# Attention value path: half of the key tiles moved from full-precision matmuls to split hi/lo F32R products

A Trainium2 kernel in Tile, reviewed for correctness before it was run.

## The reference

~~~python
import jax, jax.numpy as jnp
from jax import lax
import numpy as np
D_MODEL = 1024
BATCH = 1
SEQ = 512
DEPTH = 2
GRID_W = 64
CTX_LEN = 256
N_MIXERS = 2
N_POOL_GROUPS = 4
POOL_WINDOWS = (2, 4, 8, 16)
POOL_GROUP_DIM = D_MODEL // N_POOL_GROUPS
HEAD_DIM = 128
N_Q_HEADS = D_MODEL // HEAD_DIM
N_KV_HEADS = 2
Q_PER_KV = N_Q_HEADS // N_KV_HEADS
QKV_DIM = (N_Q_HEADS + 2 * N_KV_HEADS) * HEAD_DIM
ROPE_THETA = 10000.0
Q_BLOCK = 128
D_FF = 4 * D_MODEL
N_MOD = 6
EPS = 1e-6
N_POOL_LAYERS = (DEPTH + 1) // 2
N_ATTN_LAYERS = DEPTH // 2
kernel_name = 'hybrid_pool_attn_dit_block'
def rms_norm(x, g):
    xf = x.astype(jnp.float32)
    y = xf * lax.rsqrt(jnp.mean(xf * xf, axis=-1, keepdims=True) + EPS)
    return (y * g.astype(jnp.float32)).astype(x.dtype)
def ada_mods(cond, w, b):
    m = (jax.nn.silu(cond) @ w + b)[..., None, :]
    return jnp.split(m, N_MOD, axis=-1)
def modulate(h, shift, scale):
    return h * (1.0 + scale) + shift
def pool_mixer(h, w_pool, pool_scale):
    B, L, D = h.shape
    t = jnp.arange(L)
    hf = h.astype(jnp.float32)
    cs = jnp.concatenate([jnp.zeros((B, 1, D), jnp.float32), jnp.cumsum(hf, axis=1)], axis=1)
    outs = []
    for g, w in enumerate(POOL_WINDOWS):
        sl = slice(g * POOL_GROUP_DIM, (g + 1) * POOL_GROUP_DIM)
        lo = jnp.clip(t - w // 2, 0, L)
        hi = jnp.clip(t + w - w // 2, 0, L)
        csg = cs[..., sl]
        cnt = (hi - lo).astype(jnp.float32)[:, None]
        mean = (jnp.take(csg, hi, axis=1) - jnp.take(csg, lo, axis=1)) / cnt
        diff = (mean - hf[..., sl]).astype(h.dtype)
        outs.append(diff @ w_pool[g])
    return jnp.concatenate(outs, axis=-1) * pool_scale
def axial_rope_tables(L):
    rows = L // GRID_W
    row = jnp.broadcast_to(jnp.arange(rows)[:, None], (rows, GRID_W)).reshape(L).astype(jnp.float32)
    col = jnp.broadcast_to(jnp.arange(GRID_W)[None, :], (rows, GRID_W)).reshape(L).astype(jnp.float32)
    half = HEAD_DIM // 2
    inv_freq = jnp.power(jnp.float32(ROPE_THETA), -jnp.arange(0, half, 2, dtype=jnp.float32) / half)
    ang_r = row[:, None] * inv_freq
    ang_c = col[:, None] * inv_freq
    return (jnp.cos(ang_r)[:, None, :], jnp.sin(ang_r)[:, None, :],
            jnp.cos(ang_c)[:, None, :], jnp.sin(ang_c)[:, None, :])
def _rotate(x, cos, sin):
    x1, x2 = jnp.split(x, 2, axis=-1)
    return jnp.concatenate([x1 * cos - x2 * sin, x2 * cos + x1 * sin], axis=-1)
def apply_axial_rope(x, tables):
    cr, sr, cc, sc = tables
    xf = x.astype(jnp.float32)
    half = HEAD_DIM // 2
    out = jnp.concatenate([_rotate(xf[..., :half], cr, sr), _rotate(xf[..., half:], cc, sc)], axis=-1)
    return out.astype(x.dtype)
def qkv_project(h, w_qkv, g_q, g_k):
    B, L, _ = h.shape
    qkv = h @ w_qkv
    q = qkv[..., :N_Q_HEADS * HEAD_DIM].reshape(B, L, N_Q_HEADS, HEAD_DIM)
    k = qkv[..., N_Q_HEADS * HEAD_DIM:(N_Q_HEADS + N_KV_HEADS) * HEAD_DIM].reshape(B, L, N_KV_HEADS, HEAD_DIM)
    v = qkv[..., (N_Q_HEADS + N_KV_HEADS) * HEAD_DIM:].reshape(B, L, N_KV_HEADS, HEAD_DIM)
    return rms_norm(q, g_q), rms_norm(k, g_k), v
def attend(q, k, v):
    s = jnp.einsum('bqhgd,bkhd->bhgqk', q, k).astype(jnp.float32) * (HEAD_DIM ** -0.5)
    p = jax.nn.softmax(s, axis=-1).astype(v.dtype)
    return jnp.einsum('bhgqk,bkhd->bqhgd', p, v)
def attention_mixer(h_lat, h_ctx, w_qkv, g_q, g_k, w_o, need_ctx_out):
    B, L, D = h_lat.shape
    C = h_ctx.shape[1]
    tables = axial_rope_tables(L)
    q_l, k_l, v_l = qkv_project(h_lat, w_qkv, g_q, g_k)
    q_l = apply_axial_rope(q_l, tables)
    k_l = apply_axial_rope(k_l, tables)
    q_c, k_c, v_c = qkv_project(h_ctx, w_qkv, g_q, g_k)
    k_all = jnp.concatenate([k_c, k_l], axis=1)
    v_all = jnp.concatenate([v_c, v_l], axis=1)
    nb = L // Q_BLOCK
    qb = q_l.reshape(B, nb, Q_BLOCK, N_KV_HEADS, Q_PER_KV, HEAD_DIM).transpose(1, 0, 2, 3, 4, 5)
    o_blocks = lax.map(lambda qblk: attend(qblk, k_all, v_all), qb)
    o_lat = o_blocks.transpose(1, 0, 2, 3, 4, 5).reshape(B, L, D) @ w_o
    o_ctx = None
    if need_ctx_out:
        qc = q_c.reshape(B, C, N_KV_HEADS, Q_PER_KV, HEAD_DIM)
        o_ctx = attend(qc, k_c, v_c).reshape(B, C, D) @ w_o
    return o_lat, o_ctx
def sq_relu_mlp(h, w_in, w_out):
    return jnp.square(jax.nn.relu(h @ w_in)) @ w_out
def setup_inputs(seed: int = 0) -> dict:
    key = jax.random.key(seed)
    ks = jax.random.split(key, 20)
    f32 = jnp.float32
    nrm = lambda k, shape: jax.random.normal(k, shape, f32)
    gain = lambda k, shape: 1.0 + 0.05 * nrm(k, shape)
    return {
        'x': nrm(ks[0], (BATCH, SEQ, D_MODEL)),
        'c': nrm(ks[1], (BATCH, D_MODEL)),
        'ctx': nrm(ks[2], (BATCH, CTX_LEN, D_MODEL)),
        'c_ctx': nrm(ks[3], (D_MODEL,)),
        'w_ada': nrm(ks[4], (DEPTH, D_MODEL, N_MOD * D_MODEL)) * (0.5 * D_MODEL ** -0.5),
        'b_ada': 0.01 * nrm(ks[5], (DEPTH, N_MOD * D_MODEL)),
        'g_mix_pre': gain(ks[6], (DEPTH, D_MODEL)),
        'g_mix_post': gain(ks[7], (DEPTH, D_MODEL)),
        'g_mlp_pre': gain(ks[8], (DEPTH, D_MODEL)),
        'g_mlp_post': gain(ks[9], (DEPTH, D_MODEL)),
        'w_pool': nrm(ks[10], (N_POOL_LAYERS, N_POOL_GROUPS, POOL_GROUP_DIM, POOL_GROUP_DIM)) * POOL_GROUP_DIM ** -0.5,
        'pool_scale': 1.0 + 0.1 * nrm(ks[11], (N_POOL_LAYERS, D_MODEL)),
        'w_qkv': nrm(ks[12], (N_ATTN_LAYERS, D_MODEL, QKV_DIM)) * D_MODEL ** -0.5,
        'g_q': gain(ks[13], (N_ATTN_LAYERS, HEAD_DIM)),
        'g_k': gain(ks[14], (N_ATTN_LAYERS, HEAD_DIM)),
        'w_o': nrm(ks[15], (N_ATTN_LAYERS, D_MODEL, D_MODEL)) * D_MODEL ** -0.5,
        'w_mlp_in': nrm(ks[16], (DEPTH, D_MODEL, D_FF)) * D_MODEL ** -0.5,
        'w_mlp_out': nrm(ks[17], (DEPTH, D_FF, D_MODEL)) * D_FF ** -0.5,
    }
def reference(x, c, ctx, c_ctx, w_ada, b_ada, g_mix_pre, g_mix_post, g_mlp_pre, g_mlp_post,
              w_pool, pool_scale, w_qkv, g_q, g_k, w_o, w_mlp_in, w_mlp_out):
    for i in range(DEPTH):
        last = i == DEPTH - 1
        j = i // N_MIXERS
        sh1, sc1, gt1, sh2, sc2, gt2 = ada_mods(c, w_ada[i], b_ada[i])
        csh1, csc1, cgt1, csh2, csc2, cgt2 = ada_mods(c_ctx, w_ada[i], b_ada[i])
        h_lat = modulate(rms_norm(x, g_mix_pre[i]), sh1, sc1)
        h_ctx = modulate(rms_norm(ctx, g_mix_pre[i]), csh1, csc1)
        if i % N_MIXERS == 0:
            y_lat = pool_mixer(h_lat, w_pool[j], pool_scale[j])
            y_ctx = None if last else pool_mixer(h_ctx, w_pool[j], pool_scale[j])
        else:
            y_lat, y_ctx = attention_mixer(h_lat, h_ctx, w_qkv[j], g_q[j], g_k[j], w_o[j], not last)
        x = x + gt1 * rms_norm(y_lat, g_mix_post[i])
        m_lat = sq_relu_mlp(modulate(rms_norm(x, g_mlp_pre[i]), sh2, sc2), w_mlp_in[i], w_mlp_out[i])
        x = x + gt2 * rms_norm(m_lat, g_mlp_post[i])
        if not last:
            ctx = ctx + cgt1 * rms_norm(y_ctx, g_mix_post[i])
            m_ctx = sq_relu_mlp(modulate(rms_norm(ctx, g_mlp_pre[i]), csh2, csc2), w_mlp_in[i], w_mlp_out[i])
            ctx = ctx + cgt2 * rms_norm(m_ctx, g_mlp_post[i])
    return x
_drawn_inputs = setup_inputs
def setup_inputs(seed=0):
    import zlib
    import numpy as np
    out = dict(_drawn_inputs(seed))
    spreads = {}
    factors = {'g_mix_pre': 3.306, 'g_mix_post': 2.891, 'g_mlp_post': 2.846, 'g_q': 8.0, 'g_k': 8.0}
    for name, (base, spread) in spreads.items():
        noise = np.random.default_rng([zlib.crc32(name.encode()), seed]).standard_normal(out[name].shape)
        drawn = base * np.exp(spread * noise) if base else spread * noise
        out[name] = __import__('jax').numpy.asarray(drawn.astype(out[name].dtype))
    for name, factor in factors.items():
        out[name] = (out[name] * factor).astype(out[name].dtype)
    return out
~~~

## The kernel before

This version passed the check below.

Parts that the change does not touch are left out, as marked.

~~~python
from contextlib import ExitStack
import numpy as np
import concourse.bass as bass
from concourse import mybir
from concourse._compat import with_exitstack
from concourse.masks import make_identity
F32 = mybir.dt.float32
F32R = mybir.dt.float32r
BF16 = mybir.dt.bfloat16
AF = mybir.ActivationFunctionType
ALU = mybir.AluOpType
AX = mybir.AxisListType
PSUM = bass.MemoryType.PSUM
P = 128
D = 1024
KT = D // P
LAT = 512
CTX = 256
TOK = LAT + CTX
NL = LAT // P
NT = TOK // P
FF = 4096
NG = FF // 256
HD = 128
NQ = 8
NKV = 2
EPS = 1e-6
HALO = 8
BW = P + 2 * HALO
SEGS = ((0, LAT), (LAT, CTX))
SH1, SC1, GT1, SH2, SC2, GT2 = range(6)
CONDITIONING = ((SC1, 0, 4), (SH1, 0, 4), (SC1, 2, 2), (SH1, 2, 2), (SC1, 3, 2), (SH1, 3, 2),
                (GT1, 0, 4), (GT1, 2, 4), (SC2, 0, 4), (SH2, 0, 4), (SC2, 2, 2), (SH2, 2, 2), (SC2, 3, 2), (SH2, 3, 2))
TC_OPTS = dict(schedule_with_timeline_sim=True)
# ... lines 35 to 43 left out
def backbone(ctx: ExitStack, tc, x, c, ctx_in, c_ctx, w_ada, b_ada, g_mix_pre, g_mix_post,
# ... lines 45 to 48 left out
    const = ctx.enter_context(tc.tile_pool(name="const", bufs=1))
    small = ctx.enter_context(tc.tile_pool(name="small", bufs=8))
    rawp = ctx.enter_context(tc.tile_pool(name="rawp", bufs=3, side="right"))
    tmp = ctx.enter_context(tc.tile_pool(name="tmp", bufs=3, side="right"))
    phase0 = ctx.enter_context(tc.tile_pool(name="phase0", bufs=1, side="right")).tile([P, 8], F32, name="phase0")
    held = [ExitStack(), ExitStack()]
    def residents(stack):
        pool = stack.enter_context(tc.tile_pool(name="residents", bufs=1, side="right"))
        return (pool.tile([P, NT, D], F32, name="xr"), pool.tile([P, 2, D], F32, name="gate"),
                pool.tile([P, D], BF16, name="junk"))
    xr, gate, junk = residents(held[0])
    psA = ctx.enter_context(tc.tile_pool(name="psA", bufs=2, space=PSUM))
    psB = ctx.enter_context(tc.tile_pool(name="psB", bufs=4, space=PSUM))
    spill = ctx.enter_context(tc.tile_pool(name="spill", bufs=1, space=bass.MemoryType.DRAM)).tile([P, NT, D], F32, name="spill")
    acc = const.tile([P, NT * D], F32, name="acc")
    ident = const.tile([P, P], F32, name="ident")
    cols = const.tile([P, 128], F32, name="cols")
    gpc = const.tile([P, 32], F32, name="gpc")
    cond = const.tile([P, KT, 32], F32, name="cond")
    sel = const.tile([P, 32], F32, name="sel")
    mods = [const.tile([P, 48, 2], F32, name=f"mods{i}") for i in range(2)]
    avec = [[const.tile([P, KT, 2], F32, name=f"avec{i}{s}") for s in range(2)] for i in range(2)]
    nhalf = const.tile([P, 4], F32, name="nhalf")
    grow = const.tile([P, 2, HD], F32, name="grow")
    ra = const.tile([P, 2 * KT * TOK], F32R, name="ra")
    rb = const.tile([P, 10240], F32R, name="rb")
    phase = ctx.enter_context(tc.tile_pool(name="phase", bufs=1)).tile([P, 40], F32, name="phase")
    rawe = ExitStack()
    pools = [rawe.enter_context(tc.tile_pool(name="rawe", bufs=4))]
    unit, pinned, uheld = [rb[:, 6144:10240]], [True], [ctx.enter_context(ExitStack())]
    def open_units():
        units = uheld[0].enter_context(tc.tile_pool(name="units", bufs=1)).tile([P, 2 * 4096], F32R, name="units")
# ... lines 81 to 85 left out
    def raw_load(src, pool=None):
        t = (pool or pools[0]).tile([P, 2048], F32, tag="raw", name="raw")
# ... lines 88 to 91 left out
    def work_tile():
        return tmp.tile([P, D], F32, tag="t", name="work")
    def sm_tile(tag):
        return small.tile([P, 8], F32, tag=tag, name=tag, bufs=2 if tag == "gc" else 8)
# ... lines 96 to 108 left out
    HALVES, THIRDS = ((0, 512), (512, 512)), ((0, 512), (512, 256), (768, 256))
    class Ring:
        def __init__(self, slots, halves=False):
            self.slots, self.n, self.halves = slots, 0, halves
        def load(self, src, width, pin=False, wait=None):
            return self.place(raw_load(src, rawp), width, wait, pin)
        def place(self, raw, width, wait=None, pin=False):
            s = self.slots[self.n % len(self.slots)]
            self.n += 1
            hi, lo = s[:, 0:2048], s[:, 2048:4096]
            if wait is None and self.halves:
                split_halves(raw, hi, lo, pin)
            elif wait is None:
# ... lines 122 to 148 left out
    onesr = const.tile([P, 2], F32R, name="onesr")
# ... lines 150 to 173 left out
    pp = psB.tile([P, 512], F32, tag="b", name="pp")
# ... lines 175 to 182 left out
    def ada_mm(i, m, j, w=2):
        ps = psB.tile([P, 512], F32, tag="b", name="psada")
# ... lines 185 to 191 left out
        rows = raw[:, 0, :] if w > 2 else small.tile([P, 256], F32, tag="rows", name="rows", bufs=3)
# ... lines 193 to 218 left out
    def ada_sum(i, m, j, nc_, part):
        raw = raw_load(w_ada[i, m, j]).rearrange("p (k n) -> p k n", n=256)
        rows = []
        for c in range(nc_):
            r = small.tile([P, 256], F32, tag="rows", name="rows", bufs=3)
# ... lines 224 to 234 left out
    def ada_fin(i, m, parts, nc_):
        n = 4 * nc_
        ps = psB.tile([P, 512], F32, tag="b", name="psada")
# ... lines 238 to 253 left out
    def gate_rows(i, m, ci, halves=(0, 1)):
        gc = gate_cols(i, m, ci, *((4 * halves[0], 4 * halves[-1] + 4)))
        for h in halves:
            ps = psB.tile([P, 512], F32, tag="b", name="psg")
# ... lines 258 to 261 left out
    def gate_diag(i, m, ci, to=None):
        to = ci if to is None else to
        gc = gate_cols(i, m, ci)
        gh = small.tile([P, 2, KT], F32R, tag="gh", name="gh", bufs=2)
        ve.tensor_copy(gh[:, 0, :], gc)
        ve.tensor_tensor(out=gh[:, 1, :], in0=gc, in1=gh[:, 0, :], op=ALU.subtract)
        dg = [tmp.tile([P, KT, P], F32R, tag="t", name="diag") for _ in range(2)]
# ... lines 269 to 271 left out
        for h in range(2):
            ps = psB.tile([P, 512], F32, tag="b", name="psg")
# ... lines 274 to 276 left out
    slot = [0] * NL + [1] * (NT - NL)
    def gated(t, dst, src, n0, n1, pool=False):
        return (gp if pool else ve).tensor_tensor(out=dst[:, n0:n1], in0=src, in1=gate[:, slot[t], n0:n1], op=ALU.mult)
    def residual(t, y, n0=0, n1=D):
# ... lines 281 to 284 left out
    def modulated_pair(t, i, s, hi, lo, works, wide, fine, on_act):
# ... lines 286 to 289 left out
        for q in range(4):
            if not wide:
                ps = psB.tile([P, 2, 256], F32, tag="b", name="psx")
            elif q % 2 == 0:
                both = psA.tile([P, 4, 256], F32, tag="a", name="psx")
# ... lines 295 to 321 left out
    def turn0(t, q):
        ps = psB.tile([P, 2, 256], F32, tag="b", name="psx")
# ... lines 324 to 328 left out
    def mod0(t, q, on_act=(True, False)):
# ... lines 330 to 340 left out
        hi, lo = (z.rearrange("p k (h q n) -> p k q h n", h=2, n=P)[:, ks, t // 2] for z in (hH, hL))
        sc.copy(hi, h)
        ve.tensor_tensor(out=lo, in0=h, in1=hi, op=ALU.subtract)
    gflat = gate.rearrange("p a n -> p (a n)")
# ... lines 345 to 350 left out
    def mean_mm(k, narrow):
        g = k // 2
        if narrow:
            ps = [psB.tile([P, 512], F32, tag="b", name="psm") for _ in range(2)]
        else:
            both = psA.tile([P, 2, 512], F32, tag="a", name="psm")
            ps = [both[:, q, :] for q in range(2)]
        means[k] = ps
        for q, n in ((0, NL), (1, NT - NL)):
            for i in range(n):
                v = 0 if i == 0 else (1 if i == n - 1 else 2)
                lo = max(i * P - HALO, 0)
                hi = min((i + 1) * P + HALO, n * P)
                c0 = lo - (i * P - HALO)
                te.matmul(ps[q][:, lo:hi], accv[:, q * NL + i, k * P:(k + 1) * P],
                          bands[:, v, g, c0:c0 + hi - lo], start=(i == 0), stop=(i == n - 1),
                          skip_group_check=True)
    stage = []
    def mean_ev(k, on_act):
        if len(stage) % 2 == 0:
            stage.append(rawp.tile([P, 2048], F32, tag="raw", name="stage"))
# ... lines 372 to 375 left out
        for (t0, ln), ps, a in zip(SEGS, means[k], on_act):
            (sc.copy if a else ve.tensor_copy)(d[:, t0:t0 + ln], ps[:, 0:ln])
        means[k] = [d[:, t0:t0 + ln] for t0, ln in SEGS]
    rs, mix, yg, first = {}, {}, {}, []
    def rows_a(t):
        rs[t] = row_rstd(xr[:, t, :])
    def rows_b(t):
        scaled(accv[:, t, :], t, rs[t])
    def centred(k):
        pm, w = means.pop(k), work_tile()
        for ci, (t0, ln) in enumerate(SEGS):
            z, hi, lo = w[:, t0:t0 + ln], hH[:, k, t0:t0 + ln], hL[:, k, t0:t0 + ln]
            sa = avec[0][0][:, k, ci:ci + 1]
# ... lines 389 to 394 left out
            ve.scalar_tensor_tensor(out=lo, in0=z, scalar=b, in1=hi, op0=ALU.subtract, op1=ALU.subtract)
    wpH, wpL = rb[:, 0:2048], rb[:, 2048:4096]
    wp3H = wpH.rearrange("p (k n) -> p k n", n=256)
    wp3L = wpL.rearrange("p (k n) -> p k n", n=256)
    pw = []
    def pool_weights():
        wraw = raw_load(w_pool)
        pscale = rawp.tile([P, 2048], F32, tag="raw", name="pscale")[:, 0:D]
# ... lines 403 to 407 left out
    def pool_a(t):
        sl = slice(t * P, (t + 1) * P)
        pp_ = psA.tile([P, 2, 512], F32, tag="a", name="pspool")
        pss = [pp_[:, 0, :], pp_[:, 1, :]]
        for g in range(4):
            seq = [(a, b, k) for k in (2 * g, 2 * g + 1) for a, b in ((hH, wp3H), (hH, wp3L), (hL, wp3H))]
            for n, (a, b, k) in enumerate(seq):
                te.matmul(pss[g // 2][:, (g % 2) * 256:(g % 2 + 1) * 256], a[:, k, sl], b[:, k, :],
                          start=(n == 0), stop=(n == len(seq) - 1))
        mix[t] = pss
    def pool_ms(t):
# ... lines 419 to 430 left out
    def norm_s(t, half=False, pin=False):
        if not half:
            rs[t] = row_rstd(xr[:, t, :], pin)
            return
        ss = sm_tile("ss")
        for h in range(2):
            mean_square(xr[:, t, 512 * h:512 * h + 512], ss[:, h:h + 1])
        rs[t] = rstd(ss, 2)
    def norm_c(t, act):
        r = rs[t][:, 0:1]
        if act:
            sc.activation(accv[:, t, :], xr[:, t, :], AF.Copy, scale=r)
        else:
            ve.tensor_scalar(out=accv[:, t, :], in0=xr[:, t, :], scalar1=r, scalar2=None, op0=ALU.mult)
    def norm_pair(t, i, s, hi, lo, wide, fine, on_act):
        modulated_pair(t, i, s, hi, lo, [accv[:, t, :], accv[:, t + 1, :]], wide, fine, on_act)
# ... lines 447 to 454 left out
    CHUNKS = {TOK: chunks0, LAT: chunks1}
    hids0 = [(rb[:, 3072 * b:3072 * b + 1536], rb[:, 3072 * b + 1536:3072 * b + 3072]) for b in range(2)]
    class Inner:
        def __init__(self, g, w, aH, aL, hid, chunks_of, ntok):
# ... lines 459 to 462 left out
        def part(self, c, f, ks=range(KT)):
            (wH, wL), (aH, aL) = self.w, self.a
            if f not in self.ps:
                self.ps[f] = psA.tile([P, 2, 512], F32, tag="a", name="psin")
            ps, fs = self.ps[f], slice(f * P, (f + 1) * P)
            for k in ks:
                for n, (w, a) in enumerate(((wH, aH), (wH, aL), (wL, aH))):
                    for bank, o, t0, ln in self.chunks[c]:
                        start = k == 0 and n == 0
# ... lines 472 to 475 left out
                        else:
                            rhs = a[:, k, t0:t0 + ln]
                        te.matmul(ps[:, bank, o:o + ln], w[:, k, fs], rhs, start=start,
                                  stop=(k == KT - 1 and n == 2), skip_group_check=len(ks) < KT)
        def relu(self, f):
            r = work_tile()[:, 0:self.ntok]
# ... lines 482 to 490 left out
        def square(self, f):
            hi, lo = self.hid
            r = self.relu(f)
            if self.ntok == TOK:
                sc.activation(r, r, AF.Square)
                sc.copy(hi[:, f, :], r)
                ve.tensor_tensor(out=lo[:, f, :], in0=r, in1=hi[:, f, :], op=ALU.subtract)
                return
# ... lines 499 to 502 left out
        def run(self, between=None):
            for f in range(2):
                for c in range(len(self.chunks)):
                    self.part(c, f)
                if f and between:
                    between()
                self.square(f)
    ring = Ring(unit)
    place_of = [(t % 2) * 3 + t // 2 for t in range(NT)]
    HN = TOK // 2
    quad = lambda z, u, h: [z[:, 4 * u + k, HN * h:HN * h + HN] for k in range(4)]
    A11, A12, A21, A22 = ((quad(hH, u, h), quad(hL, u, h)) for h in range(2) for u in range(2))
    S = {}
    def spill_rows():
        for t in range(NT):
            tc.keep_in_program_order(sy.dma_start(spill[:, t], xr[:, t]))
    def sums():
        held[0].close()
        S["held"] = ExitStack()
        pool = S["held"].enter_context(tc.tile_pool(name="sums", bufs=1, side="right"))
        f, parts[0] = pool.tile([P, 8520], F32R, name="sums"), pool.tile([P, 192], F32, name="parts")
# ... lines 524 to 533 left out
        def put(n, j, a, b, op):
            hs = slice(2 * HN * j, 2 * HN * j + 2 * HN)
            wide = lambda z: z.rearrange("p (k q n) -> p k q n", k=2, n=P)
            w = work_tile()[:, 0:2 * HN]
            for m in range(2):
                ve.tensor_tensor(out=wide(w)[:, m], in0=a[:, m], in1=b[:, m], op=op)
            hi, lo = (h3[:, hs], l3[j]) if n == 3 else (z[:, hs] for z in at[n])
            sc.copy(hi, w)
            ve.tensor_tensor(out=lo, in0=w, in1=hi, op=ALU.subtract)
            return wide(w)
# ... lines 544 to 549 left out
    def weights_sums(g):
# ... lines 551 to 554 left out
        def put(reg, src, n):
            hi, lo = reg[:, 0:n], reg[:, n:2 * n]
            sc.copy(k4(hi), src)
            ve.tensor_tensor(out=k4(lo), in0=src, in1=k4(hi), op=ALU.subtract)
            ops = lambda z: [[z[:, 512 * m + P * k:512 * m + P * k + P] for k in range(4)] for m in range(n // 512)]
# ... lines 560 to 569 left out
        def put3(m0, nm, src):
            hi, lo = (z[:, 0:4, HN + P * m0:HN + P * (m0 + nm)].rearrange("p k (m n) -> p m k n", n=P) for z in (hH, hL))
            sc.copy(hi, src)
            ve.tensor_tensor(out=lo, in0=src, in1=hi, op=ALU.subtract)
            return [tuple([z[:, m, k] for k in range(4)] for z in (hi, lo)) for m in range(nm)]
# ... lines 575 to 577 left out
    class Seven:
# ... lines 579 to 582 left out
        def chain(self, bank, n, start, stop):
            (wH, wL), (aH, aL) = self.products[n]
            for k in range(4):
                for m, (w, a) in enumerate(((wH, aH), (wH, aL), (wL, aH))):
                    te.matmul(bank, w[k], a[k], start=start and k == 0 and m == 0, stop=stop and k == 3 and m == 2,
                              skip_group_check=True)
        def run(self, between=None):
            px, py = (psA.tile([P, 2, 512], F32, tag="a", name="psin") for _ in range(2))
            a, b, c, e = px[:, 0, 0:HN], px[:, 1, 0:HN], py[:, 0, 0:HN], py[:, 1, 0:HN]
            r0, r1 = (work_tile()[:, 0:TOK] for _ in range(2))
            self.chain(a, 0, True, False)
            sc.copy(b, a)
            self.chain(e, 1, True, True)
            sc.copy(r1[:, 0:HN], e)
            self.chain(a, 2, False, False)
            sc.copy(c, a)
            self.chain(b, 3, False, True)
            sc.activation(r0[:, 0:HN], b, AF.Relu)
# ... lines 601 to 609 left out
            hi, lo = self.hid
            for f, r in enumerate((r0, r1)):
                sc.activation(r, r, AF.Square)
                sc.copy(hi[:, f, :], r)
                ve.tensor_tensor(out=lo[:, f, :], in0=r, in1=hi[:, f, :], op=ALU.subtract)
    def w_in(i, g, rg, pin=False, wait=None):
# ... lines 616 to 618 left out
    st = Steps()
    for t in range(NT):
        st.at([2.965, 5.5, 6.559, 8.059, 9.559, 12.094][t], rows_a, t)
        st.at([5.159, 8.462, 12.185, 11.882, 11.6, 13.1][t], rows_b, t)
# ... lines 623 to 638 left out
    order = (4, 5, 0, 1, 2, 3)
    for n, t in enumerate(order):
        b = 55 + 3 * n
        st.at((45.3, 48.7, 55.5, 58.5, 61.5, 64.5)[n], pool_a, t)
# ... lines 643 to 662 left out
    def out_mm(i, parts, t, cols=HALVES):
        at_ = place_of[t] if i == 0 else t
        ts_ = slice(at_ * P, (at_ + 1) * P)
        seeded[t] = i == 0 and parts[0][0] > 0 and len(parts) == 1 and t in (1, 4) and stale[0] <= 0
        stale[0] -= 2
        pss = [psB.tile([P, 512], F32, tag="b", name="pso") for _ in cols]
        if seeded[t]:
            for (c0, w), ps in zip(cols, pss):
                sc.copy(ps, accv[:, t, c0:c0 + w])
        seq = [(a, f, w) for (_, (hi, lo), (wH, wL)) in parts for f in range(2)
               for a, w in ((hi, wH), (hi, wL), (lo, wH))]
        order = [(n, h) for n in range(len(seq)) for h in range(len(cols))]
        if len(parts) > 1:
            order.sort(key=lambda z: (z[0] >= (9 if cols == HALVES else 0), z[1]))
        for n, h in order:
            a, f, w = seq[n]
            te.matmul(pss[h][:, 0:cols[h][1]], a[:, f, ts_], w[:, f, cols[h][0]:sum(cols[h])],
                      start=(n == 0 and not seeded[t]), stop=(n == len(seq) - 1), skip_group_check=seeded[t])
        pso[t] = pss
    def out_ev(i, parts, t, cols=HALVES):
        for (c0, w), ps in zip(cols, pso[t]):
            d = accv[:, t, c0:c0 + w]
            if parts[0][0] == 0:
                (ve.tensor_copy if c0 and t % 3 else sc.copy)(d, ps)
            elif seeded[t]:
                sc.copy(d, ps)
            else:
                ve.tensor_tensor(out=d, in0=d, in1=ps[:, 0:w], op=ALU.add)
    def finish(i, parts, order, last, also=()):
        st = Steps()
        for z in also:
            st.at(*z)
        for n, t in enumerate(order):
            cols = THIRDS if (i, t) == (1, NL - 1) else HALVES
            st.at(5.2 * n, out_mm, i, parts, t, cols)
# ... lines 698 to 700 left out
    def mlp0(inner, hids, order, extra, mid, last, before_last):
# ... lines 702 to 709 left out
        for g in range(NG - 1):
# ... lines 711 to 714 left out
            if g:
                inner = Seven(products, hids[(g + 1) % len(hids)])
            else:
                inner = Inner(g + 1, wi, aH, aL, hids[(g + 1) % len(hids)], chunks0, TOK)
            inner.run((lambda: mid(g)) if g < NG - 2 else None)
            if g == NG - 2:
                wo_ = w_out(0, NG - 1, one(unit[1]))
            else:
                for t in range(NT):
                    out_mm(0, [part], t)
                    out_ev(0, [part], t)
        before_last()
        finish(0, [part, (NG - 1, inner.hid, wo_)], order, last)
    def mlp1(inner, last):
        nonlocal xr, gate, junk
        for t in range(NL):
            sy.dma_start(spill[:, t], xr[:, t])
        held[1].close()
        closing = ExitStack()
        pool = closing.enter_context(tc.tile_pool(name="pairs", bufs=1, side="right"))
        ops = pool.tile([P, 5 * 1024], F32R, name="pairs")
        F = pool.tile([P, 2, 2, LAT], F32, name="hid")
        m7 = pool.tile([P, 2, 512], F32, name="m7")
        pool.tile([P, 8], F32, name="phase1")
        h2 = lambda z: z.rearrange("p (f n) -> p f n", f=2)
        X = [(h2(ops[:, 1024 * n:1024 * n + 512]), h2(ops[:, 1024 * n + 512:1024 * n + 1024])) for n in range(5)]
        home = [ra[:, 4096:6144], ra[:, 6144:8192], unit[1][:, 0:2048], unit[1][:, 2048:4096],
                unit[2][:, 0:2048], unit[2][:, 2048:4096], rb[:, 4096:6144]]
        W = [(h2(z[:, 0:1024]), h2(z[:, 1024:2048])) for z in home]
        ins = [Ring([rb[:, 0:4096]]), Ring([ra[:, 0:4096]])]
        M = [accv[:, 4:6, 0:512], accv[:, 2:4, 512:1024], accv[:, 0:2, 0:512], accv[:, 2:4, 0:512],
             m7, accv[:, 4:6, 512:1024], accv[:, 0:2, 512:1024]]
        operand = [0, 1, 2, 3, 4, 0, 1]
        def put(slot_, src, pin=False):
            hi, lo = slot_
            for z in (sc.copy(hi, src), ve.tensor_tensor(out=lo, in0=src, in1=hi, op=ALU.subtract)):
                if pin:
                    tc.keep_in_program_order(z)
# ... lines 753 to 762 left out
        def squares(inner, q):
            for f in range(2):
                inner.part(len(inner.chunks) - 1, f)
                sc.activation(F[:, q, f, :], inner.relu(f), AF.Square)
            return F[:, q, :, 0:256], F[:, q, :, 256:512]
        def product(n, first_):
            (aH, aL), (wH, wL) = X[operand[n]], W[n]
            for t in range(2):
                ps = psB.tile([P, 512], F32, tag="b", name="pso")
                seq = [(a[:, f, t * P:t * P + P], w[:, f, :]) for f in range(2) for a, w in ((aH, wH), (aH, wL), (aL, wH))]
                for m, (a, w) in enumerate(seq):
                    te.matmul(ps, a, w, start=(m == 0), stop=(m == len(seq) - 1))
                if first_:
                    sc.copy(M[n][:, t], ps)
                else:
                    ve.tensor_tensor(out=M[n][:, t], in0=M[n][:, t], in1=ps, op=ALU.add)
        def inner_of(g, hid=None):
            return Inner(g, wi[g % 2], h1H, h1L, hid, chunks1, LAT)
        wi = [None, w_in(1, 1, ins[1], True)]
        (b11, b12), (b21, b22) = rows_of(0), rows_of(1)
# ... lines 783 to 839 left out
        closing.close()
        xr, gate, junk = residents(ctx)
        for t in range(NL):
            sy.dma_start(xr[:, t], spill[:, t])
        finish(1, [(NG - 2 + q, last_[q].hid, wo_[q]) for q in range(2)], range(NL), last, ((5.1, gate_diag, 1, GT2, 0),))
    dual = [(0, GT2, 2), (1, SC1, 2), (1, SH1, 2)]
# ... lines 846 to 866 left out
    def extra0(g):
# ... lines 868 to 873 left out
        if g == 2:
            sc.activation(sm_tile("sm")[:, 7:8], nhalf[:, 0:1], AF.Exp)
    kTH = rb[:, 0:1536].rearrange("p (h n) -> p h n", n=TOK)
    kTL = rb[:, 1536:3072].rearrange("p (h n) -> p h n", n=TOK)
    q32 = acc[:, 0:NL * D].rearrange("p (t n) -> p t n", n=D)
    tabs = acc[:, 4 * D:6 * D].rearrange("p (w s t n) -> p w s t n", w=2, s=2, t=NL)
# ... lines 880 to 896 left out
    def project(t, ws):
        ps = psB.tile([P, 512], F32, tag="b", name="psq")
        sl = slice(t * P, (t + 1) * P)
        for k in range(KT):
            wH, wL = ws[k // 4]
            for n, (a, w) in enumerate(((hH, wH), (hH, wL), (hL, wH))):
                te.matmul(ps, a[:, k, sl], w[:, k % 4, :], start=(k == 0 and n == 0),
                          stop=(k == KT - 1 and n == 2))
        return ps
# ... lines 906 to 914 left out
        kn = work_tile()
        a = kn[:, 0:n]
        ve.tensor_tensor(out=b3(a), in0=b3(ps[:, 0:n]), in1=r[:, 0:nh].unsqueeze(2).broadcast_to([P, nh, HD]),
                         op=ALU.mult)
        if t >= NL:
            ve.tensor_tensor(out=b3(out_), in0=b3(a), in1=grow[:, w, :].unsqueeze(1).broadcast_to([P, nh, HD]),
                             op=ALU.mult)
            return
        b = kn[:, 512:512 + n]
        for o in range(2):
            s4 = lambda z, q: z.rearrange("p (h e o d) -> p h e o d", e=2, o=2, d=32)[:, :, :, q, :]
            ve.tensor_tensor(out=s4(b, o), in0=s4(a, 1 - o),
                             in1=swap(tabs[:, w, 1, t, :], o).unsqueeze(1).broadcast_to([P, nh, 2, 32]),
                             op=ALU.mult)
        ve.tensor_tensor(out=b3(a), in0=b3(a), in1=tabs[:, w, 0, t, :].unsqueeze(1).broadcast_to([P, nh, HD]),
                         op=ALU.mult)
        ve.tensor_tensor(out=out_, in0=a, in1=b, op=ALU.add)
    chunks, qring, raw0 = {}, [], []
    def w_chunk(ch, kk, wait=None, pin=False):
        chunks.setdefault(ch, []).append(
            qring[0].load(w_qkv[ch, kk], 512, pin, wait))
    pj = {}
    def norm_a(t, cols=HALVES):
        ss = sm_tile("ss")
        for n, (c0, w) in enumerate(cols):
            mean_square(accv[:, t, c0:c0 + w], ss[:, n:n + 1])
        rs[t] = rstd(ss, len(cols))
    def norm_g(t, pool=False, cols=HALVES):
        yg[t] = work_tile()
        for c0, w in cols:
            z = gated(t, yg[t], accv[:, t, c0:c0 + w], c0, c0 + w, pool)
            if cols == THIRDS:
                tc.keep_in_program_order(z)
    values = lambda: xr[:, 4:6].rearrange("p t n -> p (t n)")[:, 0:1536].rearrange("p (t n) -> p t n", n=256)
    def kv_a(t):
        pj[t] = project(t, chunks[2])
    def kv_e(t):
        ps = pj[t]
        sc.copy(values()[:, t, :], ps[:, 256:512])
        pj[t] = ps, head_rstd(ps, NKV)
    def kv_b(t):
        ps, r = pj[t]
        kf = xr[:, 5, 512 + 256 * (t % 2):768 + 256 * (t % 2)]
        head_norm(ps, r, NKV, 1, t, kf)
        pj[t] = kf
    def kv_c(t):
        kf = pj[t]
        pk = psB.tile([P, 512], F32, tag="b", name="pk")
        for h in range(NKV):
            te.transpose(pk[:, h * P:(h + 1) * P], kf[:, h * HD:(h + 1) * HD], ident)
        pk3 = pk[:, 0:256].rearrange("p (h n) -> p h n", n=P)
        sl = slice(t * P, (t + 1) * P)
        sc.copy(kTH[:, :, sl], pk3)
        ve.tensor_tensor(out=kTL[:, :, sl], in0=pk3, in1=kTH[:, :, sl], op=ALU.subtract)
    def q_a(ch, t):
        pj[ch, t] = project(t, chunks[ch])
    def q_e(ch, t):
        ps = pj[ch, t]
        pj[ch, t] = ps, head_rstd(ps, 4)
    def q_b(ch, t):
        ps, r = pj[ch, t]
        head_norm(ps, r, 4, 0, t, q32[:, t, 512 * ch:512 * ch + 512])
    def last0(st, n, t):
        st.at([5.25, 10.45, 15.65, 20.85, 26.05, 31.25][n], norm_a, t)
        st.at([5.473, 10.6, 15.8, 21, 26.2, 31.4][n], norm_g, t, (False, False, False, False, False, False)[n])
        st.at([8.8, 14, 19.2, 24.4, 29.6, 34.8][n], norm_r, t, (False, True, False, False, False, False)[n])
        st.at([10, 16.738, 20.4, 25.6, 31.3, 36][n], norm_s, t, False, n == 4)
        st.at([12, 17.906, 22.4, 27.6, 32.8, 36.716][n], norm_c, t, True)
        if n % 2:
            st.at([18.2, 28.6, 39][n // 2], norm_pair, t - 1, 1, 0, hH, hL, True, (True, True, False)[n // 2],
                  ((True, False, False, False, False, False, False, True), (True, True, True, False, False, False, True, True), (True, False, True, False, True, False, True, False))[n // 2])
        st.at([31.4, 36.6, 41.8, 47, 55, 60.2][n], kv_a, t)
# ... lines 987 to 1004 left out
            st.at(52.01, lambda: split(*raws[1], True))
            st.at(61, w_chunk, 0, 1, raws)
            st.at(61.01, lambda: split(*raws[2], True))
            st.at(61.1, w_chunk, 1, 0, raws)
            st.at(61.11, lambda: split(*raws[3], True))
            st.at(83, w_chunk, 1, 1, raws)
            st.at(83.01, lambda: split(*raws[4], True))
            attention(st, 102.5, 2.7)
            output(st, 102.5 + 2.7 * 43.691)
    def before0():
        nonlocal xr, gate, junk
        S["held"].close()
        assert not work
        for u in due:
            ada_fin(*u[1:])
        xr, gate, junk = residents(held[1])
        gate_diag(0, GT2, 0)
        gate_diag(0, GT2, 1)
        for t in (4, 5, 0, 1, 2, 3):
            sy.dma_start(xr[:, t], spill[:, t])
        qring.append(Ring([unit[0], unit[2], unit[1]]))
        w_chunk(2, 0, raw0)
    oH = ra[:, 0:4096].rearrange("p (h n) -> p h n", n=LAT)
    oL = ra[:, 4096:8192].rearrange("p (h n) -> p h n", n=LAT)
    qTs = [(z[:, 0:512], z[:, 512:1024]) for z in (unit[0][:, 0:1024], unit[0][:, 1024:2048])]
    qbuf = lambda h: qTs[h if h < 2 else 2 + h % 2]
    aring = Ring([ra[:, 8192:12288], unit[0], None, None])
    soft = {}
    def open_soft():
        uheld[0].close()
        pool = uheld[0].enter_context(tc.tile_pool(name="soft", bufs=1))
        qs = pool.tile([P, 2 * 1024], F32R, name="qs")
        qTs.extend((qs[:, 1024 * i:1024 * i + 512], qs[:, 1024 * i + 512:1024 * i + 1024]) for i in range(2))
        soft["t"] = pool.tile([P, NT, LAT], F32, name="pT")
        ps = [pool.tile([P, TOK], F32, name=f"p{i}") for i in range(2)]
        soft["p"] = ps
    def close_soft():
        uheld[0].close()
        open_units()
        aring.slots[2:] = unit[1:]
    pbuf = lambda i: soft["p"][i - 1] if i in (1, 2) else (gate[:, 1, 0:TOK], acc[:, 4 * D:4 * D + TOK])[i // 2]
    def wo_unit(ch, kk, wait=None):
        return aring.load(w_o[ch, kk], 512, True, wait)
    steps = [(h, t) for h in range(NQ) for t in range(NL)]
    smx = {}
    def q_head(h):
        qH, qL = qbuf(h)
        pq = psB.tile([P, 512], F32, tag="b", name="pq")
        for t in range(NL):
            te.transpose(pq[:, t * P:(t + 1) * P], q32[:, t, h * HD:(h + 1) * HD], ident)
        sc.copy(qH, pq)
        ve.tensor_tensor(out=qL, in0=pq, in1=qH, op=ALU.subtract)
    def s_scores(i):
        h, t = steps[i]
        qH, qL = qbuf(h)
        kv = h // 4
        ps = psA.tile([P, 2, 512], F32, tag="a", name="pss")
        sl = slice(t * P, (t + 1) * P)
        for n, (a, b) in enumerate(((qH, kTH), (qH, kTL), (qL, kTH))):
            for c2 in range(2):
                te.matmul(ps[:, c2, 0:384], a[:, sl], b[:, kv, 384 * c2:384 * c2 + 384],
                          start=(n == 0), stop=(n == 2))
        v = ps[:, :, 0:384]
        sm = sm_tile("sm")
        ve.tensor_reduce(out=sm[:, 0:1], in_=v, axis=AX.XY, op=ALU.max, negate=True)
        sc.activation(pbuf(i % 4).rearrange("p (c n) -> p c n", n=384), v, AF.Exp, bias=sm[:, 0:1],
                      accum_out=sm[:, 1:2])
        smx[i] = sm
    def s_norm(i):
        sm, p = smx[i], pbuf(i % 4)
        ve.reciprocal(sm[:, 2:3], sm[:, 1:2])
        ve.tensor_scalar(out=p, in0=p, scalar1=sm[:, 2:3], scalar2=None, op0=ALU.mult)
    def s_turn(i):
        _, t = steps[i]
        sl = slice(t * P, (t + 1) * P)
        p = pbuf(i % 4)
        for b in range(2):
            ps = psB.tile([P, 3, P], F32, tag="b", name="pspt")
            for j in range(3):
                k = 3 * b + j
                te.transpose(ps[:, j, :], p[:, k * P:(k + 1) * P], ident)
            sc.copy(soft["t"][:, 3 * b:3 * b + 3, sl], ps)
    def s_values(i):
        h, t = steps[i]
        half = t // 2
        kv = h // 4
        hs = slice(kv * HD, (kv + 1) * HD)
        qs = slice(256 * half, 256 * half + 256)
        po = psB.tile([P, 512], F32, tag="b", name="po")
        for kt in range(NT):
            te.matmul(po[:, 0:256], values()[:, kt, hs], soft["t"][:, kt, qs], start=(kt == 0), stop=(kt == NT - 1))
        sc.copy(oH[:, h, qs], po[:, 0:256])
        ve.tensor_tensor(out=oL[:, h, qs], in0=po[:, 0:256], in1=oH[:, h, qs], op=ALU.subtract)
    wo = {0: [], 1: []}
    h1H = ra[:, 8192:12288].rearrange("p (k n) -> p k n", n=LAT)
    h1L = unit[0].rearrange("p (k n) -> p k n", n=LAT)
    y1 = acc[:, 0:NL * D].rearrange("p (t n) -> p t n", n=D)
    ss1, ps1 = {}, {}
    early = Ring([rb[:, 0:4096]])
    def attn_cols(ch, t):
        if (ch, t) == (1, NL - 1):
            return THIRDS[1:]
        return ((512 * ch, 512),)
    def attn_mm(ch, t):
        sl = slice(t * P, (t + 1) * P)
        ps1[t] = []
        for c0, width in attn_cols(ch, t):
            ps = psB.tile([P, 512], F32, tag="b", name="psy")[:, 0:width]
            o = c0 - 512 * ch
            for k in range(KT):
                wH, wL = wo[ch][k // 4]
                for n, (a, w) in enumerate(((oH, wH), (oH, wL), (oL, wH))):
                    te.matmul(ps, a[:, k, sl], w[:, k % 4, o:o + width], start=(k == 0 and n == 0),
                              stop=(k == KT - 1 and n == 2))
            ps1[t].append(ps)
    def attn_ev(ch, t):
        if ch == 0:
            ss1[t] = sm_tile("ss")
        for n, ((c0, width), ps) in enumerate(zip(attn_cols(ch, t), ps1[t])):
            gated(t, y1[:, t, :], ps, c0, c0 + width)
            mean_square(ps, ss1[t][:, ch + n:ch + n + 1])
        if ch:
            rs[t] = rstd(ss1[t], 1 + len(ps1[t]))
    first1 = []
    def attention(st, base, unit_t):
        at = lambda i, fn, *args: st.at(base + unit_t * i, fn, *args)
        for i, (h, t) in enumerate(steps):
            if t == 0:
                at([-2, 3, 4.542, 7.928, 13.236, 15.602, 19.752, 23.755][h], q_head, h)
# ... lines 1134 to 1157 left out
    def output(st, base):
        at = lambda i, fn, *args: st.at(base + i, fn, *args)
        for n, (ch, t) in enumerate(((0, 0), (0, 1), (1, 0), (0, 2), (1, 1), (0, 3), (1, 2), (1, 3))):
            b = 5.2 * n
            at(b, attn_mm, ch, t)
# ... lines 1163 to 1172 left out
        parts[1] = small.tile([P, 32], F32, tag="part", name="part", bufs=1)
        for j in range(4):
            at((7, 12, 17, 25)[j], ada_sum, 1, GT2, j, 1, parts[1][:, 8 * j:8 * j + 8])
        raws = []
        at(20, lambda: first1.append(Inner(0, w_in(1, 0, early, False, raws), h1H, h1L, None, chunks1, LAT)))
        at(32, lambda: split(*raws[0]))
    def fin_b(t):
        y = yg.pop(t)
        for n0, n1 in ((0, 512), (512, D)):
            residual(t, y, n0, n1)
            sy.dma_start(out[0, t * P:(t + 1) * P, n0:n1], xr[:, t, n0:n1])
    def last1(st, n, t):
        cols = THIRDS if t == NL - 1 else HALVES
# ... lines 1186 to 1190 left out
_INS = ["x", "c", "ctx", "c_ctx", "w_ada", "b_ada", "g_mix_pre", "g_mix_post", "g_mlp_pre", "g_mlp_post",
# ... lines 1192 to 1214 left out
def _rope_tables():
    half = HD // 2
    t = np.arange(LAT)
    inv = np.power(np.float32(10000.0), -np.arange(0, half, 2, dtype=np.float32) / np.float32(half)).astype(np.float32)
    parts = []
# ... lines 1220 to 1242 left out
def kernel(**inputs):
# ... lines 1244 to 1250 left out
    args = [nc.dram_tensor(n, a.shape, mybir.dt.from_np(a.dtype), kind="ExternalInput").ap()
            for n, a in arrays.items()]
    res = nc.dram_tensor("out_0", (1, LAT, D), F32, kind="ExternalOutput").ap()
# ... lines 1254 to 1258 left out
~~~

## The change

The product of probabilities and values ran as six F32 matmuls per half head. This version keeps key tiles 0 to 2 in F32. It stores tiles 3 to 5 of both the values and the transposed probabilities as F32R high and low parts, and uses the three-product scheme already used for the projections and scores. The split values take a free stretch of `rb` behind the key transposes, and the split probabilities enlarge the `soft` pool. Both kinds of product accumulate into one PSUM bank.

~~~diff
--- before.py
+++ after.py
@@ -944,14 +944,20 @@
         for c0, w in cols:
             z = gated(t, yg[t], accv[:, t, c0:c0 + w], c0, c0 + w, pool)
             if cols == THIRDS:
                 tc.keep_in_program_order(z)
-    values = lambda: xr[:, 4:6].rearrange("p t n -> p (t n)")[:, 0:1536].rearrange("p (t n) -> p t n", n=256)
+    values = lambda: xr[:, 4, 0:768].rearrange("p (t n) -> p t n", n=256)
+    vH = rb[:, 3072:3840].rearrange("p (t n) -> p t n", n=256)
+    vL = rb[:, 3840:4608].rearrange("p (t n) -> p t n", n=256)
     def kv_a(t):
         pj[t] = project(t, chunks[2])
     def kv_e(t):
         ps = pj[t]
-        sc.copy(values()[:, t, :], ps[:, 256:512])
+        if t < 3:
+            sc.copy(values()[:, t, :], ps[:, 256:512])
+        else:
+            sc.copy(vH[:, t - 3, :], ps[:, 256:512])
+            ve.tensor_tensor(out=vL[:, t - 3, :], in0=ps[:, 256:512], in1=vH[:, t - 3, :], op=ALU.subtract)
         pj[t] = ps, head_rstd(ps, NKV)
     def kv_b(t):
         ps, r = pj[t]
         kf = xr[:, 5, 512 + 256 * (t % 2):768 + 256 * (t % 2)]
@@ -1034,9 +1040,10 @@
         uheld[0].close()
         pool = uheld[0].enter_context(tc.tile_pool(name="soft", bufs=1))
         qs = pool.tile([P, 2 * 1024], F32R, name="qs")
         qTs.extend((qs[:, 1024 * i:1024 * i + 512], qs[:, 1024 * i + 512:1024 * i + 1024]) for i in range(2))
-        soft["t"] = pool.tile([P, NT, LAT], F32, name="pT")
+        halves = pool.tile([P, 2, 3, LAT], F32R, name="pTh")
+        soft["t"] = pool.tile([P, 3, LAT], F32, name="pT"), halves[:, 0], halves[:, 1]
         ps = [pool.tile([P, TOK], F32, name=f"p{i}") for i in range(2)]
         soft["p"] = ps
     def close_soft():
         uheld[0].close()
@@ -1082,18 +1089,26 @@
             ps = psB.tile([P, 3, P], F32, tag="b", name="pspt")
             for j in range(3):
                 k = 3 * b + j
                 te.transpose(ps[:, j, :], p[:, k * P:(k + 1) * P], ident)
-            sc.copy(soft["t"][:, 3 * b:3 * b + 3, sl], ps)
+            full, hi, lo = (z[:, :, sl] for z in soft["t"])
+            if b == 0:
+                sc.copy(full, ps)
+            else:
+                sc.copy(hi, ps)
+                ve.tensor_tensor(out=lo, in0=ps, in1=hi, op=ALU.subtract)
     def s_values(i):
         h, t = steps[i]
         half = t // 2
         kv = h // 4
         hs = slice(kv * HD, (kv + 1) * HD)
         qs = slice(256 * half, 256 * half + 256)
         po = psB.tile([P, 512], F32, tag="b", name="po")
-        for kt in range(NT):
-            te.matmul(po[:, 0:256], values()[:, kt, hs], soft["t"][:, kt, qs], start=(kt == 0), stop=(kt == NT - 1))
+        full, hi, lo = soft["t"]
+        seq = [(values()[:, kt, hs], full[:, kt, qs]) for kt in range(3)]
+        seq += [(v[:, kt, hs], p[:, kt, qs]) for kt in range(3) for v, p in ((vH, hi), (vL, hi), (vH, lo))]
+        for n, (v, p) in enumerate(seq):
+            te.matmul(po[:, 0:256], v, p, start=(n == 0), stop=(n == len(seq) - 1))
         sc.copy(oH[:, h, qs], po[:, 0:256])
         ve.tensor_tensor(out=oL[:, h, qs], in0=po[:, 0:256], in1=oH[:, h, qs], op=ALU.subtract)
     wo = {0: [], 1: []}
     h1H = ra[:, 8192:12288].rearrange("p (k n) -> p k n", n=LAT)
~~~

## The check

The check is the build for the chip, then a run in the instruction-level simulator with its race detector on. The run must end, and the outputs must be finite and agree with the reference within bounds. The ways it can end:

A. it passes
B. a data race: two accesses to the same memory (SBUF, PSUM or DRAM) that nothing orders, a PSUM bank conflict among them
C. a semaphore race: a wait that different increments can meet, or an increment or clear that is not ordered with a wait and can change what the wait sees
D. deadlock or hang: instructions wait on each other for ever, whether the build finds the cycle, the simulator stops, or the run times out
E. NaN or inf turns up in an output or on the way
F. wrong values: finite, but they differ from the reference by more than the check allows
G. a read of memory that was never written or still holds another tile's data, or an access out of bounds
H. the build refuses the kernel: no space, an operand or instruction that the hardware rules do not allow, or a check of the builder such as low-precision accumulation
I. the chip stops the program with an error

## The review, before the run

**Space in `rb` (least trusted).** `kTH` and `kTL` take columns 0 to 3071. `vH` is 3072:3840 and `vL` is 3840:4608, each 3 × 256 columns, so `t - 3` in 0..2 stays inside. `unit[0]` starts at 6144, so the qkv weight ring and the early `qTs` do not touch them.

The earlier owner is `hids0[1]`, whose hi half is exactly 3072:4608. `finish` still reads both hidden buffers there. Its last `out_mm` is at 5.2 × 5 = 26, while the first `kv_a` is at 31.4, so every `kv_e` write is traced after those reads. Tile then gives the write-after-read wait on `rb`.

The next owner is `early = Ring([rb[:, 0:4096]])`, which covers `vH` and the first 256 columns of `vL`. Its split runs at output base + 32. `attn_mm` starts at base + 0 and reads `oH` for all eight heads, so every `s_values` is traced before that split. `home[6]`, `rb[:, 4096:6144]`, belongs to `mlp1`, later still. A hidden user of 3072:4608 in the omitted lines would break this, but none of the visible attention buffers lies there.

**Values left in `xr`.** `xr[:, 4, 0:768]` gives tiles 0 to 2 the same addresses as before. The write set is a subset of the old one, so the ordering against the `xr[:, 4]` reads is unchanged. `kf` in `xr[:, 5, 512:]` is untouched.

**Pool `soft`.** Words per partition are 2048 (`qs`) + 3072 (`pTh`) + 1536 (`pT`) + 2 × 768 (`p`) = 8192. The closed `units` tile is 2 × 4096 = 8192, so the fit is exact. Every tile size in bytes is a multiple of 128, so padding adds nothing. `units` and `residents(held[1])` are already open together in `before0`, so the peak does not rise. `close_soft` reopens the same 8192 words.

**`kv_e`.** ScalarE writes `vH` from `ps`, then VectorE reads `ps` and `vH` and writes `vL`. The `vH` dependency orders the two, and `head_rstd` and `kv_b` still follow on the same PSUM tile. The subtract has one PSUM input and one SBUF input, within the one-PSUM-input limit in the Trainium skill's "PSUM — Partial Sum Buffer". In `kv_e` no PSUM tile is added or kept past its old last reader, so its `psB` slot has the same lifetime.

**`s_turn`.** For `b == 0`, k is 0..2 and goes to `full`. For `b == 1`, k is 3..5 and goes to `hi` and `lo`. All are `[P, 3, 128]` slices matching `ps`. The next head's writes wait on the previous `s_values` reads through tile tracking. Each half is written for two `t` before it is read, so no column is read unwritten.

**`s_values`.** `seq` has 3 + 9 = 12 entries, with start at 0 and stop at 11, all on `po[:, 0:256]`. Operand pairs agree in dtype: F32 with F32 from `values()` and `full`, and F32R with F32R for the rest. Tile index `kt` of `vH` matches key tile `kt + 3` of `hi`. Mixing F32 and F32R matmuls in one group is new in the code shown. The accumulator is fp32 for both and only the first matmul sets start, so nothing is cleared midway.

**Numerics.** Dropping only `vL` × `lo` is the approximation already used for scores, projections and MLPs. Probabilities are normalised before the transpose. The sharp softmax amplifies score error, and the scores are unchanged.

**Build rules.** `rb` and `pTh` are F32R tiles written by ScalarE copies and VectorE subtracts, the same pattern as `kTH`/`kTL`. `halves[:, 0]` is an ordinary view like `xr[:, t]`. N = 256 and M = 128 are within limits.

**Deadlock.** The change adds one tile with its own slot, `pTh`, and no semaphore. The extra VectorE work depends only on earlier instructions.

Chances: A 0.88, B 0.02, C 0.01, D 0.02, E 0.01, F 0.02, G 0.01, H 0.025, I 0.005.

Forecast: A

## The result

The version passed the check. It also gave the right result on a Trainium2 chip.

## Which parts matter

Each of these was run through the same check:

- the change without its part at lines 953 to 953 (from `sc.copy(values()[:, t, :], ps[:, 256:512])`) of the kernel before: was refused by the build ("IndexError: index 4 for dimension 1 is out of range [0, 3) for [128, 3, 256]. Note bass does not support negative indexing. /   line 727, in mlp0: finish(0, [part, (NG - 1, inner.hid, wo_)], order, last) /   line 700, in finish: st.run()")

## Why

**Indices.** `values()` shrinks from six key tiles to three, so every use of its tiles 3 to 5 has to move. `kv_e` branches on `if t < 3` and sends the rest to `vH[:, t - 3, :]` and `vL[:, t - 3, :]`.

The left-out run decides this part. With the old `sc.copy(values()[:, t, :], ps[:, 256:512])` kept, the build stopped with "index 4 for dimension 1 is out of range [0, 3) for [128, 3, 256]", inside `finish` called from `mlp0`. The new `values` cannot be built with the old `kv_e`. On the reading side, `seq` takes `full` with `values()` for three tiles, then `hi` and `lo` with `vH` and `vL` for three. `s_turn` fills `hi` and `lo` from `k = 3 * b + j` with `b == 1`, so local index `kt` means key tile `kt + 3` on both sides. A mismatch there could stay in range and pair probabilities with the wrong keys (not run).

**Space in `rb`.** `kTL = rb[:, 1536:3072]` ends where `vH` starts. `vL` ends at 4608, below `rb[:, 6144:10240]`, the first unit. The range equals the high half of `hids0[1]`, whose last reads are the `out_mm` calls of `finish`, the last at step 5.2 × 5 = 26. The first `kv_a` is at 31.4, and Tile makes the later write wait for the earlier reads.

The next writer in the code shown is the split into `early = Ring([rb[:, 0:4096]])` at output step 32. The `attn_mm` for token tile 2 is entry 3 of the list, at 15.6, and it needs the second half of every head in `oH`. The value matmuls therefore have to come earlier in the code than the split. Starting `vH` at 2048 instead would have overwritten part of `kTL` (not run).

**Space in `soft`.** Per partition the pool holds 2048 + 3072 + 1536 + 1536 = 8192 words, the size of the `units` tile it replaces. Leaving `pT` at six tiles beside `pTh` would make 9728 words. Whether that still fits was not run.

**PSUM group.** `s_values` issues 3 + 9 = 12 matmuls into `po[:, 0:256]`, with `start=(n == 0)` and `stop=(n == len(seq) - 1)`. The Trainium skill's "PSUM — Partial Sum Buffer" says a starting matmul clears the written bits of its whole bank on the quadrants it writes, and later ones add where the bit is set. On the chip a second start on the first F32R product would have replaced the sum of key tiles 0 to 2 (not run). The passing run shows that F32 and F32R products may share one group here.

**Two engines on one PSUM tile.** In `kv_e` and in the `b == 1` branch, ScalarE reads the PSUM tile to make the high part. VectorE then reads the same PSUM tile and that high part to make the low part. The data dependency on the high part orders the two engines.

**Numerics.** The low part is the value minus the stored high part and is itself stored as F32R. Of the four products of the parts, only `vL` by `lo` is left out. The projections and scores drop the same term. Dropping `(vL, hi)` or `(vH, lo)` as well would lose accuracy; by how much was not run.

**Not settled.** The calls of `s_turn` and `s_values` are in lines left out, so their exact steps cannot be counted here. No run moved the buffers, and none measured the error margin or the speed.

## On a chip

The version gave the right result on a Trainium2 chip, so nothing is open for that run. In general a simulator pass does not itself show how silicon treats ScalarE and VectorE reads of one PSUM bank at the same time, which the Trainium skill's "PSUM — Partial Sum Buffer" says can raise an error and return wrong data. Here each added ScalarE copy and the VectorE subtract after it are ordered through `vH` and `hi`.

## The review in hindsight

The forecast was right. The step that decided it was tracing both neighbours in time of `rb[:, 3072:4608]`: `hids0[1]` before, `early` and `home[6]` after. Adding up `soft` to exactly 8192 words closed the space question, and the count of 3 + 9 matmuls with a single start closed the PSUM one. Checking that `t - 3` stays in 0..2 covered the new index in `kv_e`; the review did not say in words that the old write to `values()` at tiles 3 to 5 would be out of range, which is what the build refused.

One argument has a gap. The review says "`attn_mm` starts at base + 0 and reads `oH` for all eight heads, so every `s_values` is traced before that split." The first `attn_mm` takes token tile 0, which lies in half 0 only (`qs = slice(256 * half, 256 * half + 256)`), so it says nothing about the second half. The entry that needs half 1 is `(0, 2)`, at 5.2 × 3 = 15.6. That is still before the split at 32, so the conclusion stands.

## What to carry to other kernels

When a buffer is narrowed and part of its content moves elsewhere, find every writer and reader of the old view. A writer left on the old index was refused by the build here, but a wrong offset that stays in range would not meet that check. For a region taken over inside a shared tile, name the owner before and the owner after, and place their last read and first write in code order. When products of two kinds share one PSUM group, check that only the first matmul of the whole sequence starts it, since on the chip a later start drops the partial sum without an error.
